# A change to a kernel

A Trainium2 kernel in raw Bass. Each change is traced through the code before it is run; then its result is given, and at the end why.

## The inputs

From the reference program:

~~~python
D_MODEL = 1024
BATCH = 1
SEQ = 256
DEPTH = 2
N_A = DEPTH // 2
N_B = DEPTH - N_A
HEAD_DIM = 64
CHUNK = 128
N_SG = 12
SG_WIDTH = N_SG * HEAD_DIM
DIL_PAIRS = ((128, 1), (512, 4), (2048, 16))
HEADS_PER_DIL = 4
N_DIL_HEADS = HEADS_PER_DIL * len(DIL_PAIRS)
DIL_Q_WIDTH = N_DIL_HEADS * HEAD_DIM
DIL_OUT_WIDTH = HEADS_PER_DIL * HEAD_DIM
N_MEM = 256
MEM_HEADS = 4
MEM_WIDTH = MEM_HEADS * HEAD_DIM
N_EXPERTS = 16
N_EXPERT_GROUPS = 4
EXPERTS_PER_GROUP = N_EXPERTS // N_EXPERT_GROUPS
TOP_K = 2
D_EXPERT = 1024
MOE_BLOCK = 128
ALPHA = (2 * DEPTH) ** 0.25
BETA = (8 * DEPTH) ** -0.25
LN_EPS = 1e-5
ATT_SCALE = 1.0 / math.sqrt(HEAD_DIM)
RET_HEADS = 8
RET_DK = 64
RET_DV = 128
RET_CHUNK = 128
RET_THETA = 10000.0
DSA_HEADS = 8
DSA_DIM = 64
ROT_DIM = DSA_DIM // 4
ROPE_THETA = 500000.0
IDX_HEADS = 4
IDX_DIM = 64
TOPK_MAX = 256
Q_BLOCK = 128
RWKV_HEADS = 8
RWKV_DIM = 64
DECAY_LORA = 64
AAA_LORA = 64
GATE_LORA = 128
RWKV_GN_EPS = 64e-5
D_FF = 2816
RMS_EPS = 1e-6
def setup_inputs(seed=0):
    out = dict(first_inputs(seed))
    for name, value in second_inputs(seed + 1).items():
        if name != "x":
            out[name + "_2"] = value
    return out
def setup_inputs(seed=0):
    import zlib
    import numpy as np
    out = dict(_drawn_inputs(seed))
    spreads = {}
    factors = {'sg_ln_g': 7.659,
     'sg_ln_b': 3.231,
     'norm_ffa_2': 2.7,
     'rwkv_w2_2': 8.0,
     'rwkv_a0_2': 2.848,
     'rwkv_k_k_2': 26.378,
     'rwkv_k_a_2': 5.21,
     'rwkv_ln_w_2': 16.819,
     'rwkv_ln_b_2': 23.986,
     'norm_ffb_2': 4.198,
     'norm_final_2': 22.842}
    for name, (base, spread) in spreads.items():
        noise = np.random.default_rng([zlib.crc32(name.encode()), seed]).standard_normal(out[name].shape)
        drawn = base * np.exp(spread * noise) if base else spread * noise
        out[name] = __import__('jax').numpy.asarray(drawn.astype(out[name].dtype))
    for name, factor in factors.items():
        out[name] = (out[name] * factor).astype(out[name].dtype)
    return out
~~~

## The kernel

This version passes the check below. Parts that the changes do not touch are left out, as marked.

~~~python
from contextlib import ExitStack
import math
import numpy as np
import concourse.bass as bass
from concourse import mybir
F32 = mybir.dt.float32
F32R = mybir.dt.float32r
I32 = mybir.dt.int32
ALU = mybir.AluOpType
ACT = mybir.ActivationFunctionType
AX = mybir.AxisListType
P = 128
D = 1024
KC = D // P
SEQ = 256
T = SEQ // P
LAYERS = 2
HD = 64
SG = 768
N_SG = SG // HD
# ... lines 21 to 28 left out
RH, RDV = 8, 128
# ... lines 30 to 34 left out
CH = 64
ALPHA = (2 * LAYERS) ** 0.25
LN_EPS, RMS_EPS, GN_EPS = 1e-5, 1e-6, 64e-5
SCALE = 1.0 / math.sqrt(HD)
# ... lines 39 to 41 left out
DECAY = math.exp(-0.5)
# ... lines 43 to 46 left out
BANKS = 4
# ... lines 48 to 77 left out
def constants():
# ... lines 79 to 82 left out
    one["ident"] = np.eye(P, dtype=f)
    one["before"] = (s < t).astype(f)
    one["ones"] = np.ones((P, P), f)
    one["zeros"] = np.zeros((P, P), f)
    one["iota"] = np.broadcast_to(np.arange(CAP, dtype=f) + 1, (P, CAP))
    one["causal_qp"] = (s <= t).astype(f)
    q = (i[:, None, None] + P * np.arange(T)[None, :, None])
    k = np.arange(SEQ)[None, None, :]
    one["reldist"] = (k - q).astype(f).reshape(P, -1)
    for d in DILATIONS:
        ok = (k <= q) & ((q - k) % d == 0) & ((q - k) // d <= DIL_WINDOW)
# ... lines 94 to 103 stand in the diff
    m = 1
    while m < CH:
        lv.append(((sc // (2 * m) == tc // (2 * m)) & (sc % (2 * m) < m) & (tc % (2 * m) >= m)).astype(f))
        m *= 2
    two["levels"] = np.concatenate(lv, 1)
    two["ident_chunk"] = (sc == tc).astype(f)
    two["ones"] = np.ones((P, P), f)
    two["headsum"] = ((s // HD) == (t // HD)).astype(f)
    gam = np.log(1.0 - 2.0 ** (-5.0 - np.arange(RH, dtype=np.float64)))
    rel = np.arange(SEQ)[None, None, :] - i[:, None, None]
    dec = np.where(rel >= 0, np.exp(gam[None, :, None] * np.maximum(rel, 0)), 0.0) * HD ** -0.5
    two["decay"] = dec.astype(f).reshape(P, -1)
# ... lines 116 to 139 left out
    def next(self, k=1):
        self.n += k
        return self.value(self.n)
# ... lines 143 to 147 left out
    def take(self):
        place, turn = self.n % self.size, self.n // self.size
        self.n += 1
        return place, turn
# ... lines 152 to 154 left out
def build(nc, a, out, regions=("A", "moe0", "B", "moe1", "two"), layers_two=LAYERS):
    (c1_at, _), (c2_at, _) = constants()
    NC = max(max(v[1] for v in c1_at.values()), max(v[1] for v in c2_at.values()))
    with ExitStack() as ctx:
        def sb(name, shape, dt=F32):
            return ctx.enter_context(nc.sbuf_tensor(name, shape, dt))
# ... lines 161 to 169 left out
        XT, XH = sb_twice("x_chan", [P, KC, SEQ])
        H, H_parts = sb_twice("h_tok", [P, T, D])
        GB = sb("norm_gain_bias", [P, 2, D])
        C = sb("tables", [P, NC + 512])
        ARENA = 21760
        W, W_parts = sb_twice("arena", [P, ARENA])
        ps = ctx.enter_context(nc.psum_tensor("psum", [P, 8, 512], F32))
# ... lines 177 to 194 left out
        def tab(at, name, *shape):
            lo, hi = at[name]
            v = C[:, lo:hi]
            if shape:
                v = v.rearrange("p (a b) -> p a b", b=shape[-1])
            return v
        ident = tab(c1_at, "ident")
# ... lines 202 to 210 left out
        SEMS = {r: stage_semaphores("_" + r, slots) for r, slots in RING_OF.items()}
        s_full, s_free, s_slot, s_acc_full, s_acc_free, s_used, s_v2p, s_a2p, s_v2a, s_a2v = SEMS["A"]
        def use(semaphores):
            nonlocal s_full, s_free, s_slot, s_acc_full, s_acc_free, s_used, s_v2p, s_a2p, s_v2a, s_a2v
            s_full, s_free, s_slot, s_acc_full, s_acc_free, s_used, s_v2p, s_a2p, s_v2a, s_a2v = semaphores
# ... lines 216 to 223 left out
        s_factors = sem("dilated_factors_known")
        s_room = sem("arena_free_for_experts")
# ... lines 226 to 232 stand in the diff
            def __init__(self, eng, name):
                self.e, self.name = eng, name
                self.jobs, self.pieces = Ring(RING_OF["A"]), Ring(BANKS)
                self.next_high, self.in_high = 0, {}
                self.c = {k: Counter(s) for k, s in
                          (("acc", s_acc_full), ("accf", s_acc_free), ("v2p", s_v2p), ("a2p", s_a2p),
                           ("v2a", s_v2a), ("a2v", s_a2v), ("nb", s_nb), ("aj", s_aj),
                           ("hi", s_hi), ("split", s_split),
                           ("gates", s_gates), ("half", s_half), ("x", s_x), ("root", s_root_known), ("exp", s_exp))}
                for k, s in s_load.items():
# ... lines 243 to 302 left out
            def skip(self, k=1):
                self.pieces.n += k
            def take(self):
                return self.pieces.take()[0]
            def filled(self):
                return self.pieces.value((self.pieces.n - 1) // BANKS + 1)
            def emptied(self):
                return self.pieces.value((self.pieces.n - 1) // BANKS + 1)
            def read_out(self, n):
                return self.pieces.value(n // BANKS + 2)
        class Tensor(Engine):
            def pad(self):
                while self.pieces.n % BANKS:
                    b = self.take()
                    self.e.wait_ge(s_free[b], self.emptied())
                    self.e.nop().then_inc(s_full[b], 1)
                while self.jobs.n % self.jobs.size:
                    self.jobs.take()
            def mm(self, *args, **kw):
                return nc.tensor.matmul(*args, **kw)
            def transposes(self, blocks):
                b = self.take()
                self.e.wait_ge(s_free[b], self.emptied())
                for lo, src, rows, cols in blocks:
                    last = nc.tensor.transpose(ps[0:cols, b, lo:lo + rows], src, ident[0:rows, 0:rows])
                last.then_inc(s_full[b], 1)
                return b
# ... lines 330 to 413 left out
        class Lanes(Engine):
            def other_jobs(self, k):
                self.jobs.n += k
            def sync(self):
                self.e.drain()
            def pad(self, owner=False):
                while self.pieces.n % BANKS:
                    if owner:
                        b = self.take()
                        self.e.wait_ge(s_full[b], self.filled())
                        self.e.nop().then_inc(s_free[b], 1)
# ... lines 425 to 430 left out
        def tiny(*shape):
            size = int(np.prod(shape))
            lo = tiny_at[0]
            tiny_at[0] += size
            assert tiny_at[0] <= 1200
            r = small[:, lo:lo + size]
            if len(shape) == 2:
                r = r.rearrange("p (a b) -> p a b", b=shape[1])
            elif len(shape) == 3:
                r = r.rearrange("p (a b c) -> p a b c", b=shape[1], c=shape[2])
            return r
        lay = Layout()
# ... lines 443 to 448 left out
        CAT_L, X_L, MEM_H, MEM_L = (view(lo, KC, SEQ, of=W_parts) for lo in (3584, 5632, 0, 7680))
        special = lay.at
        UG, SGW, SWT = lay(T, 2 * SG), lay(N_SG, P), lay(N_SG, P)
        lay = Layout(special)
        QT, KT, VV = lay(6, SEQ), lay(6, SEQ), lay(T, SG)
        SBUFF, BIAS = lay(2, T, SEQ), lay(2, T, SEQ)
        lay = Layout(after_mem)
# ... lines 456 to 465 left out
        def of_table(lo):
            return C[:, lo:lo + 2 * D].rearrange("p (k n) -> p k n", n=D)
# ... lines 468 to 471 left out
        LSUM, MX, NMX, RCP = (tiny(DIL_HEADS, T) for _ in range(4))
        ST, MVAR, RSTD = tiny(T, 12, 6)[:, :, 0:4, :], tiny(T, 2), tiny(T)
# ... lines 474 to 481 stand in the diff
        WR_FLAT = WR.rearrange("p k n -> p (k n)")
        LOGIT_PARTS = sb("logit_parts", [P, SEQ])
        BR = tiny(EXPERTS)
        LG, PR, SEL, E01, GATES, POS, PSEL = (tiny(T, EXPERTS) for _ in range(7))
        GSUM, PAIR, TOP_GROUP = tiny(T, 12), tiny(T, 4), tiny(T, 8)
        GATHER_COLS = tiny(LAYERS * 2, KC)
        WORK, WORK2, TOP = tiny(T, 24), tiny(T, 24), tiny(T, 8)
        CNT = tiny(8)
        POS2, GT2 = tiny(T, 2), tiny(T, 2)
        LSE, LW = tiny(DIL_HEADS, T), tiny(DIL_HEADS, T)
        LM, LS4 = tiny(DIL_OUT, T), tiny(DIL_OUT, T)
        NPASS = sb("n_passes", [1, 1], I32)
# ... lines 494 to 510 left out
        pe, v, s, g, sp = (Tensor(nc.tensor, "pe"), Lanes(nc.vector, "v"), Lanes(nc.scalar, "s"),
                           Relay(nc.gpsimd, "g"), Stream(nc.sync, "sp"))
# ... lines 513 to 515 left out
        def copy_channels(en, mine, dst, n_chunks, gain=None, bias=None):
            for i, c in enumerate(range(0, n_chunks, 2)):
# ... lines 518 to 523 left out
                for j in range(m):
                    src, o = ps[:, b, j * SEQ:(j + 1) * SEQ], dst[:, c + j, :]
                    if gain is not None:
# ... lines 527 to 529 left out
                        else:
                            last = nc.scalar.activation(o, src, ACT.Identity, scale=gain[:, c + j:c + j + 1],
                                                        bias=bias[:, c + j:c + j + 1])
# ... lines 533 to 544 left out
        def pe_turn_tokens(src=H, ready=None, between=None, ahead=0, turns=0):
# ... lines 546 to 548 left out
            banks = [pe.take() for _ in range(KC // 2)]
# ... lines 550 to 565 left out
        def chunk_ready(entry, k):
            if k % 2 == 0:
                pe.e.wait_ge(s_free[(entry + k // 2) % BANKS], pe.read_out(entry + k // 2))
# ... lines 569 to 578 left out
        def v_scores(heads, probs, bias=None, settle=True):
# ... lines 580 to 601 left out
        def s_scores(heads, probs, bias=False):
            for h in heads:
                if bias:
# ... lines 605 to 607 left out
                    for t in range(T):
                        last = nc.scalar.activation(probs[:, h, t, :], BUF["scores"][:, i, t, :], ACT.Exp,
                                                    bias=NMX[:, h, t:t + 1], accum_out=LSUM[:, h, t:t + 1])
                    last.then_inc(s_a2v, 1)
                else:
# ... lines 613 to 615 left out
                    for t in range(T):
                        last = nc.scalar.activation(probs[:, h, t, :], ps[:, b, t * SEQ:(t + 1) * SEQ], ACT.Exp,
                                                    bias=NMX[:, h, t:t + 1], scale=SCALE,
# ... lines 619 to 706 left out
        def s_load_gb(gain, bias, n, wait=True):
# ... lines 708 to 722 left out
        def copy_piece(en, dst):
            b = en.take()
            en.e.wait_ge(s_full[b], en.filled())
            if en is s:
                nc.scalar.activation(dst, heads2(b), ACT.Copy).then_inc(s_free[b], 1)
            else:
                nc.vector.tensor_copy(dst, heads2(b)).then_inc(s_free[b], 1)
        def v_take_acc(dst):
            v.e.wait_ge(s_acc_full, v.c["acc"].next())
            nc.vector.tensor_copy(dst, ps[:, 4, :].rearrange("p (c n) -> p c n", n=SEQ)).then_inc(s_acc_free, 1)
# ... lines 733 to 758 left out
        def v_add_experts(l, between=None):
# ... lines 760 to 770 left out
            for t in range(T):
# ... lines 772 to 777 left out
                nc.vector.bn_aggr(MVAR[:, t, :], ST[:, t, 0:2, :]).then_inc(s_v2a, 1)
# ... lines 779 to 785 left out
        def pe_a():
            pe.e.wait_ge(s_load["ident"], 16)
            pe_keep_busy(9)
            pe.e.wait_ge(s_load["mem"], 16)
            pe.to_channels(H, KC)
            mem, x = (MEM_H, MEM_L), (XH, X_L)
            pe_chan(mem, 0)
            pe.e.wait_ge(s_load["x"], 16)
# ... lines 794 to 797 left out
            pe.e.wait_ge(s_free[done % BANKS], pe.read_out(done))
            for i in range(2 * SG // BLK):
# ... lines 800 to 804 left out
                if i == 1:
                    pe.e.wait_ge(s_load["sgw"], 32)
                    for i4 in range(2):
# ... lines 808 to 815 stand in the diff
            pe.e.wait_ge(s_v2p, pe.c["v2p"].next())
            for i in range(3):
# ... lines 818 to 825 left out
            pe.e.wait_ge(s_free[(q_piece) % BANKS], pe.read_out(q_piece))
# ... lines 827 to 849 left out
            for n in (pe.pieces.n - 2, pe.pieces.n - 1):
                pe.e.wait_ge(s_free[n % BANKS], pe.read_out(n))
        def s_a():
            s.e.dma_start(C[:, 0:P], a["tables1"][:, 0:P]).then_inc(s_load["ident"], 16)
# ... lines 854 to 883 left out
            for i in range(LAYERS):
                for j, x in enumerate((a["ln1_g"], a["ln1_b"])):
                    s.e.dma_start(GATHER_COLS[:, 2 * i + j, :].rearrange("p (j k) -> p j k", k=2),
                                  x[i].rearrange("(j q k) -> q j k", q=P, k=2)).then_inc(s_load["route_bias_cols"], 16)
# ... lines 888 to 891 left out
        def v_a():
# ... lines 893 to 905 left out
            v.e.wait_ge(s_load["tables1"], 16)
            def masked(i):
                b = v.take()
                v.e.wait_ge(s_full[b], v.filled())
                for j in range(4):
                    last = nc.vector.tensor_tensor(SWT[:, i * 4 + j, :], ps[:, b, j * P:(j + 1) * P],
                                                   tab(c1_at, "causal_qp"), ALU.mult)
# ... lines 913 to 916 left out
            v.skip()
            masked(2)
# ... lines 919 to 925 stand in the diff
            v.e.wait_ge(s_load["gb"], 32)
            v_norm(UG[:, :, SG:2 * SG], SG, LN_EPS, GB[:, 0, 0:SG], GB[:, 1, 0:SG])[-1].then_inc(s_v2p, 1)
# ... lines 928 to 946 left out
            nc.vector.nop().then_inc(s_v2p, 1)
# ... lines 948 to 974 left out
        def sp_a():
            sp.blocks(a["w_mem_k"][0], 0, MEM_W)
            sp.e.dma_start(H[:, :, :], a["mem"].rearrange("(t p) n -> p t n", p=P)).then_inc(s_load["mem"], 16)
            sp.blocks(a["w_mem_v"][0], 0, MEM_W)
            sp.e.dma_start(X[:, :, :], a["x"].rearrange("(t p) n -> p t n", p=P)).then_inc(s_load["x"], 16)
            sp.blocks(a["w_in_a"], 0, (RAW - 2) * BLK)
            sp.e.dma_start(C[:, P:a["tables1"].shape[1]], a["tables1"][:, P:]).then_inc(s_load["tables1"], 16)
            sp.e.dma_start(SGW[:, :, :], a["sg_w"].rearrange("g p q -> p g q")).then_inc(s_load["sgw"], 16)
            sp.e.dma_start(SGBR[:, :], a["sg_b"]).then_inc(s_load["sgw"], 16)
            sp.e.dma_start(WR[:, :, :], a["w_router"].rearrange("(k p) n -> p k n", p=P)).then_inc(s_load["router"], 16)
            sp.e.dma_start(BR[:, :], a["b_router"].partition_broadcast(P)).then_inc(s_load["route_bias_cols"], 16)
# ... lines 986 to 991 stand in the diff
            sp.blocks(a["w_out_a"], 0, D)
        slopes = [float(2.0 ** (-8.0 * (h + 1) / DIL_HEADS)) for h in range(DIL_HEADS)]
# ... lines 994 to 996 left out
        def pe_score_pair(p, q, k):
            banks = []
            for _ in range(2):
                banks.append(pe.take())
                pe.e.wait_ge(s_free[banks[-1]], pe.emptied())
            for t in range(T):
                for i, h in enumerate((2 * p, 2 * p + 1)):
                    last = pe.mm(ps[:, banks[i], t * SEQ:(t + 1) * SEQ], q(h)[:, t * P:(t + 1) * P], k(h),
                                 start=True, stop=True)
                    if t == T - 1:
                        last.then_inc(s_full[banks[i]], 1)
# ... lines 1008 to 1012 left out
        def pe_value_pair(p, turned, out, val, probs):
            for n in turned:
                pe.e.wait_ge(s_free[n % BANKS], pe.read_out(n))
# ... lines 1016 to 1019 left out
        def pe_b():
# ... lines 1021 to 1028 left out
            pe.e.wait_ge(s_free[q_piece % BANKS], pe.read_out(q_piece))
# ... lines 1030 to 1035 left out
            for n in k_pieces:
                pe.e.wait_ge(s_free[n % BANKS], pe.read_out(n))
            def score(p):
                pe_score_pair(p, lambda h: QT[rows_of(h), h // 2, :], lambda h: KT[rows_of(h), h // 2, :])
            def values(p, turned):
                if p % 2 == 0:
                    done = v_pieces[p // 2]
                    pe.e.wait_ge(s_free[done % BANKS], pe.read_out(done))
# ... lines 1044 to 1059 left out
            def memory_values(heads, pieces):
                for h, n in zip(heads, pieces):
                    pe.e.wait_ge(s_free[n % BANKS], pe.read_out(n))
# ... lines 1063 to 1119 left out
        def s_b():
# ... lines 1121 to 1124 left out
            gain, bias = norm_col("ln2_g", 0), norm_col("ln2_b", 0)
            for c in range(0, KC, 2):
                b = s.take()
                s.e.wait_ge(s_full[b], s.filled())
                for j in range(2):
                    last = nc.scalar.activation(XH[:, c + j, :], ps[:, b, j * SEQ:(j + 1) * SEQ], ACT.Identity,
                                                scale=gain[:, c + j:c + j + 1], bias=bias[:, c + j:c + j + 1])
# ... lines 1132 to 1191 left out
        def v_b():
# ... lines 1193 to 1196 left out
            gain, bias = norm_col("ln2_g", 0), norm_col("ln2_b", 0)
# ... lines 1198 to 1279 left out
            sums = [LSE[:, d * 4:(d + 1) * 4, :] for d in range(3)]
# ... lines 1281 to 1354 left out
        def pe_moe(l):
# ... lines 1356 to 1404 left out
            def step(j, opened, act, spares=(None, None)):
                rows = []
# ... lines 1407 to 1425 left out
            def half_step(half, opened):
                rows = []
# ... lines 1428 to 1512 left out
        def s_moe(l):
# ... lines 1514 to 1546 left out
            for k in range(4):
                gain, bias = (GATHER_COLS[:, 2 * l + x, k:k + 1] for x in range(2))
                last = nc.scalar.activation(XG[:, k, :], ps[:, b, k * P:(k + 1) * P], ACT.Identity,
                                            scale=gain, bias=bias)
# ... lines 1551 to 1560 left out
        def v_moe(l):
# ... lines 1562 to 1717 left out
            for k in range(4):
                gain, bias = (GATHER_COLS[:, 2 * l + x, 4 + k:5 + k] for x in range(2))
# ... lines 1720 to 1863 left out
        PV = tiny(PV_N)
        PV_BOTH = tiny(LAYERS * PV_STEP)
        OMMU, OMKA = tiny(RW_CHUNKS), tiny(4)
# ... lines 1867 to 1873 stand in the diff
        lay = Layout()
        AH, AL, XL = (lay(n, SEQ, of=W_parts) for n in (D_FF // P, D_FF // P, KC))
        FSIL, FTMP, RATE = lay(2, SEQ), lay(2, SEQ), lay(SEQ)
        HALF_RATE = tiny(T)
        HIGH = [ring_parts[:, RAW + i, :] for i in range(HIGHS)] + [H_parts.rearrange("p t n -> p (t n)")]
        lay = Layout()
# ... lines 1880 to 1883 left out
        RVT, RGT, QKT, STM, RO = lay(T, D), lay(T, D), lay(KC, SEQ), lay(4, 384), lay(T, D)
# ... lines 1885 to 1887 left out
        lay = Layout(branch)
        DCT = lay(KC, SEQ)
        IS, RL, WORKD, MASK = lay(T, SEQ), lay(T, SEQ), lay(T, SEQ), lay(T, SEQ)
        DPRB, DSB, DPTR = lay(DH, T, SEQ), lay(2, T, SEQ), lay(4, T, SEQ)
# ... lines 1892 to 1899 stand in the diff
        NGT = VCM.rearrange("p a b -> p (a b)").rearrange("p (t n) -> p t n", t=T)
# ... lines 1901 to 1907 stand in the diff
        YTS, MTMPS = YO, view(7680, T, BLK)
        GATES_S = [view(lo, T, BLK) for lo in (15360, 15872, 4608, 5120)]
        YOH, YOL = view(11264, 4, SEQ, of=W_parts), view(12288, 4, SEQ, of=W_parts)
        GATES_W = view(4096, T, D)
        AM, YM = view(4096, 2 * WH, CH), view(14336, 2 * WH, CH)
# ... lines 1913 to 1918 stand in the diff
        def v_rms(between=None):
            for t in range(T):
# ... lines 1921 to 1926 left out
        def s_rate(t):
# ... lines 1928 to 1930 left out
            nc.scalar.activation(RSTD[:, t:t + 1], SS[:, t:t + 1], ACT.Sqrt, bias=EPS[:, :],
                                 scale=1.0 / D).then_inc(s_root_known, 1)
# ... lines 1933 to 1967 left out
        def pe_tok(act, entry=None, first_inc=None, late=None):
# ... lines 1969 to 1971 left out
            for t in range(T):
                for k in range(KC):
                    if entry is not None and t == 0:
                        chunk_ready(entry, k)
                    if late is not None and t == 0 and k == KC - 2:
                        pe.e.wait_ge(s_free[late % BANKS], pe.read_out(late))
# ... lines 1978 to 2001 left out
        def s_high(dst, gain, n_chunks=KC, first=0):
            for c in range(first, n_chunks, 2):
                b = s.take()
                s.e.wait_ge(s_full[b], s.filled())
                for j in range(2):
                    last = nc.scalar.activation(dst[:, c + j, :], ps[:, b, j * SEQ:(j + 1) * SEQ], ACT.Copy,
                                                scale=1.0 if gain is None else gain[:, c + j:c + j + 1])
                last.then_inc(s_a2v, 1)
        def v_low(dst, high, gain, n_chunks=KC, first=0):
# ... lines 2011 to 2080 left out
        def s_ffn(gain, ahead=None):
# ... lines 2082 to 2085 left out
            for i in range(FF_STEPS):
# ... lines 2087 to 2089 left out
                for j in range(2):
# ... lines 2091 to 2093 left out
                    s.e.wait_ge(s_v2a, s.c["v2a"].next())
                    nc.scalar.activation(FSIL[:, j, :], FTMP[:, j, :], ACT.Silu).then_inc(s_a2v, 1)
# ... lines 2096 to 2103 left out
        def v_ffn(gain, ahead=None):
# ... lines 2105 to 2107 left out
            for i in range(FF_STEPS):
# ... lines 2109 to 2112 left out
                banks = []
# ... lines 2114 to 2121 left out
                for j, (b, full) in enumerate(banks):
                    v.e.wait_ge(s_full[b], full)
                    nc.vector.tensor_tensor(FTMP[:, j, :], ps[:, b, 0:SEQ], RATE[:, :], ALU.mult).then_inc(s_v2a, 1)
                v.sync()
                for j, (b, _) in enumerate(banks):
                    v.e.wait_ge(s_a2v, v.c["a2v"].next())
# ... lines 2128 to 2142 left out
            nc.vector.nop().then_inc(s_acc_free, 1)
# ... lines 2144 to 2164 left out
            sp.load(wo[(FF_STEPS - 1) * BLK:, :], 2, D)
        def s_params(l):
# ... lines 2167 to 2173 stand in the diff
                for l in range(LAYERS):
                    lo = l * PV_STEP + at
                    s.e.dma_start(ROWS[lo:lo + n, :], a[name + "_2"][l:l + 1, :].rearrange("o (c p) -> (o c) p", p=P))\
                        .then_inc(s_load["rows"], 16)
                at += n
        def pe_params():
            pe.e.wait_ge(s_load["rows"], 16 * LAYERS * len(PV_ROWS))
            pe.transposes([(0, ROWS[:, :], P, P)])
        def v_params():
            b = v.take()
            v.e.wait_ge(s_full[b], v.filled())
            nc.vector.tensor_copy(PV_BOTH[:, :], ps[:, b, 0:LAYERS * PV_STEP]).then_inc(s_free[b], 1)
# ... lines 2186 to 2198 left out
        def s_merge_retention():
            for n in range(4):
                s_ahead(18 + 2 * n, 19 + 2 * n)
                if n >= 2:
                    s.e.wait_ge(s_free[(s.pieces.n - 3) % BANKS], s.read_out(s.pieces.n - 3))
                b = s.take()
                s.e.wait_ge(s_full[b], s.filled())
                nc.scalar.activation(GATEB[:, n % 2], heads2(b), ACT.Sigmoid).then_inc(s_free[b], 1)
                s.skip()
        def v_merge_retention(n):
# ... lines 2209 to 2211 left out
            v.e.wait_ge(s_free[(v.pieces.n - 2) % BANKS], v.read_out(v.pieces.n - 2))
# ... lines 2213 to 2218 left out
        def pe_merge_sparse(n):
            pe_tok((XH, XLM))
            sparse_slot[0] = pe.gemm_tok(YTS, kc=4, col=(n % 2) * BLK, width=2 * BLK,
                                         slot=sparse_slot[0] if n % 2 else None)
        def s_merge_sparse(n):
            b = s.take()
            s.e.wait_ge(s_full[b], s.filled())
            nc.scalar.activation(GATES_S[n], heads2(b), ACT.Sigmoid).then_inc(s_free[b], 1)
# ... lines 2227 to 2232 left out
        def v_merge_sparse(n):
            v.skip()
            b = v.take()
            v.e.wait_ge(s_full[b], v.filled())
            v.e.wait_ge(s_free[(v.pieces.n - 2) % BANKS], v.read_out(v.pieces.n - 2))
            v_add_gated(n, b, GATES_S[n], MTMPS[:, :, :])
            v.sync()
# ... lines 2240 to 2334 left out
        def s_retention():
# ... lines 2336 to 2348 left out
            for h0 in range(0, RH, 2):
                b = s.take()
                s.e.wait_ge(s_full[b], s.filled())
                dst = RO[:, :, h0 * RDV:(h0 + 2) * RDV].rearrange("p t (h n) -> p t h n", h=2)
# ... lines 2353 to 2509 left out
        def v_sparse():
# ... lines 2511 to 2545 left out
            def softmax_head(h):
# ... lines 2547 to 2555 left out
                nc.vector.tensor_scalar(NMX[:, h, :], MX[:, h, :], -1.0, None, ALU.mult).then_inc(s_v2a, 1)
# ... lines 2557 to 2578 left out
            nc.vector.nop().then_inc(s_acc_free, 1)
        def g_sparse():
            g.skip(4 + IH)
            g_merge_retention()
            g.skip(2)
# ... lines 2584 to 2590 stand in the diff
            pe.e.wait_ge(s_v2p, pe.c["v2p"].next())
            for c in range(0, n_chunks, 2):
# ... lines 2593 to 2615 left out
        def v_rates_of_tokens(first, second, op1, op2):
# ... lines 2617 to 2620 left out
            nc.vector.nop().then_inc(s_v2a, 1)
        def v_reciprocal_of_rates():
            v.e.wait_ge(s_a2v, v.c["a2v"].next())
# ... lines 2624 to 2627 left out
        def pe_rwkv():
# ... lines 2629 to 2643 left out
            pe.e.wait_ge(s_acc_free, pe.c["accf"].peek())
            pe_merge_sparse(0)
# ... lines 2646 to 2662 stand in the diff
                for j in range(2):
# ... lines 2664 to 2679 stand in the diff
            pe.e.wait_ge(s_v2p, pe.c["v2p"].next())
            for x in (BK[:, 0], BK[:, 1], VCM):
                for t in range(T):
                    pe.transposes([(c * P, x[:, c, t * P:(t + 1) * P], P, P) for c in range(4)])
            for h in range(WH):
                b = pe.take()
                pe.e.wait_ge(s_free[b], pe.emptied())
                for i in range(2):
                    for n in range(N_CH):
                        tok = slice(n * CH, (n + 1) * CH)
# ... lines 2690 to 2704 left out
            def settled(k=2):
                for n in range(k):
                    pe.e.wait_ge(s_free[(pe.pieces.n - 1 - n) % BANKS], pe.read_out(pe.pieces.n - 1 - n))
# ... lines 2708 to 2712 left out
            for lv in range(1, n_levels):
                pe.e.wait_ge(s_v2p, pe.c["v2p"].next())
                y_at = {}
                for i in (0, WH):
                    if x_at[i] % BANKS != pe.pieces.n % BANKS:
                        pe.e.wait_ge(s_free[x_at[i] % BANKS], pe.read_out(x_at[i]))
                    y_at[i] = product(AM, XM, i)
                for i in (0, WH):
                    pe.e.wait_ge(s_free[y_at[i] % BANKS], pe.read_out(y_at[i]))
# ... lines 2722 to 2748 left out
            for n in range(N_CH):
# ... lines 2750 to 2752 left out
                if n:
# ... lines 2754 to 2768 left out
                    pe.e.wait_ge(s_free[(pe.pieces.n - 3) % BANKS], pe.read_out(pe.pieces.n - 3))
                    pe.e.wait_ge(s_free[(pe.pieces.n - 2) % BANKS], pe.read_out(pe.pieces.n - 2))
# ... lines 2771 to 2801 left out
            pe_headsum_of_tokens(TMP)
            gate_products(4)
# ... lines 2804 to 2810 stand in the diff
            nc.scalar.activation(LR[0:64, 0, :], LR[0:64, 0, :], ACT.Tanh)
            nc.scalar.activation(LR[:, 1, :], LR[:, 1, :], ACT.Sigmoid).then_inc(s_a2p, 1)
# ... lines 2813 to 2847 stand in the diff
            s_ahead(37)
            for i in range(3):
# ... lines 2850 to 2884 left out
            for i in range(2):
                s.e.wait_ge(s_v2a, s.c["v2a"].next())
                nc.scalar.activation(flat(YOH[:, 2 * i:2 * i + 2, :]), flat(YO[:, 2 * i:2 * i + 2, :]),
                                     ACT.Copy).then_inc(s_a2v, 1)
            s_part_high()
        def v_shifted_channels(c):
            dst = [WR_[:, c] for c in range(4)] + [WK_[:, c] for c in range(4)] + [VCM[:, c] for c in range(4)] \
# ... lines 2892 to 2904 left out
        def v_rwkv():
# ... lines 2906 to 2909 left out
            nc.vector.nop().then_inc(s_v2a, 1)
            for c in range(4):
                nc.vector.tensor_scalar(KKN[:, c], WK_[:, c], pv("rwkv_k_k")[:, c:c + 1], None, ALU.mult)
            v.sync()
            nc.vector.tensor_tensor(TMP[:, :, :], KKN[:, :, :], KKN[:, :, :], ALU.mult).then_inc(s_v2p, 1)
# ... lines 2915 to 2933 stand in the diff
                                        ALU.mult, ALU.add)
            v.sync()
            nc.vector.tensor_tensor(WK_[:, :, :], WK_[:, :, :], AR[:, 0], ALU.mult)
            v.sync()
            nc.vector.tensor_tensor(AR[:, 1], WK_[:, :, :], WR_[:, :, :], ALU.mult)
            v.sync()
# ... lines 2940 to 2957 stand in the diff
            nc.vector.tensor_copy(PC[:, :, :], PI.rearrange("p c (n j) -> p c n j", j=CH)[:, :, :, CH - 1])
            v.sync()
            nc.vector.tensor_tensor(BK[:, 0], BK[:, 0], IPI[:, :, :], ALU.mult).then_inc(s_v2p, 1)
            v_ahead(35)
            v_merge_sparse(2)
            v_merge_sparse(3)
# ... lines 2964 to 3055 left out
            nc.vector.nop().then_inc(s_v2p, 1)
# ... lines 3057 to 3069 left out
            for c in range(0, 4, 2):
                b = v.take()
                v.e.wait_ge(s_full[b], v.filled())
                for j in range(2):
                    y = YO[:, c + j]
                    last = nc.vector.scalar_tensor_tensor(y, y, pv("rwkv_ln_w")[:, c + j:c + j + 1],
# ... lines 3076 to 3078 left out
            for c in (0, 2):
                nc.vector.tensor_tensor(YO[:, c:c + 2, :], YO[:, c:c + 2, :], BON[:, c:c + 2, :], ALU.add).then_inc(s_v2a, 1)
            for c in (0, 2):
                v.e.wait_ge(s_a2v, v.c["a2v"].next())
                nc.vector.tensor_tensor(YOL[:, c:c + 2, :], YO[:, c:c + 2, :], f32(YOH[:, c:c + 2, :]),
                                        ALU.subtract).then_inc(s_v2p, 1)
            v_part_low()
        def g_rwkv():
# ... lines 3087 to 3095 stand in the diff
            g.skip(6 + WH + 2 + 6 * (n_levels - 2) + 4 + 4 + 6 * N_CH - 4 + 5)
        def pe_two():
            pe.stage("two")
            for l in range(layers_two):
# ... lines 3100 to 3105 left out
                pe.e.wait_ge(s_load["tables2"], 16)
# ... lines 3107 to 3118 left out
        def s_two():
# ... lines 3120 to 3122 left out
            for l in range(layers_two):
                if l == 0:
                    s_ffn_early()
                s_ffn(pv("norm_ffa"), lambda: s_ahead(0, 1))
                if l == 0:
                    s.e.dma_start(C[:, P:a["tables2"].shape[1]], a["tables2"][:, P:]).then_inc(s_load["tables2"], 16)
                    s.e.dma_start(GB[:, 0, :], a["norm_final_2"].partition_broadcast(P)).then_inc(s_load["gb"], 16)
                s_params(l)
                s_rms()
# ... lines 3132 to 3138 stand in the diff
                s_ffn_early()
                s.skip(4)
                s_root_table()
                s_ffn(pv("norm_ffb"), s_ffn_early if l + 1 < layers_two else None)
            s_rms()
        def v_two():
            v.stage("two")
# ... lines 3146 to 3150 left out
            v.e.wait_ge(s_load["gb"], 160)
# ... lines 3152 to 3158 left out
            for l in range(layers_two):
# ... lines 3160 to 3164 left out
                v.e.wait_ge(s_load["tables2"], 16)
# ... lines 3166 to 3181 left out
                nc.vector.nop().then_inc(s_free[b], 1)
                v_ffn(pv("norm_ffb"), (lambda: early_and_params(l + 1)) if l + 1 < layers_two else None)
            v.e.wait_ge(s_load["gb"], 176)
# ... lines 3185 to 3271 left out
    (_, tables1), (_, tables2) = constants()
# ... lines 3273 to 3290 left out
~~~

## The check

Each version is built for the chip and then run in the instruction-level simulator with its race detector on. The run must end, and the outputs must be finite and agree with the reference within bounds. A version can fail by a data race, a semaphore race, a deadlock, NaN or inf, wrong values, a read of memory that it has not written, or a refusal by the build. The simulator fills memory that was never written with NaN and refuses most reads of bytes that still belong to an earlier tile.

## Change 1, to the kernel above

~~~diff
--- before.py
+++ after.py
@@ -94,10 +94,7 @@
         one[f"dil{d}"] = np.where(ok, 0.0, NEG).astype(f).reshape(P, -1)
     two = {}
     two["ident"] = one["ident"]
-    same = (s // CH) == (t // CH)
-    strict = ((s < t) & same).astype(f)
-    incl = ((s <= t) & same).astype(f)
-    two["cumulate"] = np.concatenate([strict, incl], 1)
+    two["within_chunk"] = np.broadcast_to((np.arange(SEQ) % CH != 0).astype(f), (P, SEQ))
     sc, tc = s % CH, np.arange(CH)[None, :]
     two["chunk_masks"] = np.concatenate([sc < tc, sc <= tc] * 4, 1).astype(f)
     lv = []
@@ -226,7 +223,7 @@
         s_gained = sem("gain_and_bias_read")
         s_spare = [sem(f"spare_rows_loaded{i}") for i in range(SPARES)]
         s_load = {n: sem(f"loaded_{n}") for n in
-                  ("norms", "x", "mem", "tables1", "tables2", "ident", "sgw", "router", "route_bias_cols", "gb", "rows", "lora", "w0")}
+                  ("norms", "x", "mem", "tables1", "tables2", "ident", "sgw", "router", "route_bias_cols", "gb", "rows", "lora")}
         s_out = sem("stored")
         block = ctx.enter_context(nc.Block())
         class Engine:
@@ -474,8 +471,9 @@
         EPS, LNEPS, READY = tiny(1), tiny(1), tiny(1)
         SGB = tiny(N_SG)
         NORMS = (("ln1_g", 0), ("ln1_b", 0), ("ln1_g", 1), ("ln1_b", 1), ("ln2_g", 0), ("ln2_b", 0))
-        NORM_COLS = tiny(len(NORMS) * KC)
-        NORM_ROWS = sb("norm_rows", [len(NORMS) * KC, P])
+        NORM_N, W0_N = len(NORMS) * KC, LAYERS * 4
+        NORM_COLS = tiny(NORM_N + W0_N)
+        NORM_ROWS = sb("norm_rows", [NORM_N + W0_N, P])
         TOP2, LOW2, BEST = tiny(T * GROUPS, 2), tiny(T * GROUPS, 2), tiny(T * GROUPS)
         SGBR = sb("sg_bias_rows", [N_SG, P])
         WR = sb("router_weights", [P, KC, EXPERTS])
@@ -808,8 +806,8 @@
                         pe.transposes([(j * P, SGW[:, i4 * 4 + j, :], P, P) for j in range(4)])
                 if i == 2:
                     pe.transposes([(j * P, SGW[:, 8 + j, :], P, P) for j in range(4)])
-                    pe.e.wait_ge(s_load["norms"], 16 * len(NORMS))
-                    pe.transposes([(0, SGBR[:, :], N_SG, P), (64, NORM_ROWS[:, :], len(NORMS) * KC, P)])
+                    pe.e.wait_ge(s_load["norms"], 16 * (len(NORMS) + 1))
+                    pe.transposes([(0, SGBR[:, :], N_SG, P), (64, NORM_ROWS[:, :], NORM_N + W0_N, P)])
             pe_chan(x)
             q_piece = pe.pieces.n - 1
             pe_chan(mem)
@@ -919,7 +917,7 @@
             b = v.take()
             v.e.wait_ge(s_full[b], v.filled())
             nc.vector.tensor_copy(SGB[:, :], ps[:, b, 0:N_SG])
-            nc.vector.tensor_copy(NORM_COLS[:, :], ps[:, b, 64:64 + len(NORMS) * KC]).then_inc(s_free[b], 1)
+            nc.vector.tensor_copy(NORM_COLS[:, :], ps[:, b, 64:64 + NORM_N + W0_N]).then_inc(s_free[b], 1)
             for _ in range(4):
                 v_part_low()
             v.skip(3)
@@ -986,6 +984,8 @@
             for i, (name, l) in enumerate(NORMS):
                 sp.e.dma_start(NORM_ROWS[i * KC:(i + 1) * KC, :], a[name][l:l + 1, :].rearrange("o (c p) -> (o c) p", p=P))\
                     .then_inc(s_load["norms"], 16)
+            sp.e.dma_start(NORM_ROWS[NORM_N:NORM_N + W0_N, :], a["rwkv_w0_2"].rearrange("l (c p) -> (l c) p", p=P))\
+                .then_inc(s_load["norms"], 16)
             sp.blocks(a["w_in_a"], (RAW - 2) * BLK, 2 * SG + MEM_W)
             sp.blocks(a["w_mem_k"][1], 0, MEM_W)
             sp.blocks(a["w_mem_v"][1], 0, MEM_W)
@@ -1867,7 +1867,6 @@
         SS = tiny(T)
         ROWS = sb("parameter_rows", [P, P])
         LORA, G2 = GB[:, 1, 0:512], GB[:, 1, 512:1024]
-        W0B = C[:, NC:NC + 512]
         PC = tiny(4, 4)
         RSS = tiny(T, RH)
         WI = tiny(T, IH)
@@ -1892,8 +1891,8 @@
         TOP8, RCP_TOK = tiny(T, 8), tiny(T, DH)
         RATES = view(branch + KC * SEQ, 2, SEQ)
         lay = Layout()
-        WR_, WK_, LR, WA, KKN, LWT, PI, IPI = (lay(4, SEQ), lay(4, SEQ), lay(2, SEQ), lay(4, SEQ), lay(4, SEQ),
-                                               lay(T, 512), lay(4, SEQ), lay(4, SEQ))
+        WR_, WK_, LR, WA, KKN, LW_, PI, IPI = (lay(4, SEQ), lay(4, SEQ), lay(2, SEQ), lay(4, SEQ), lay(4, SEQ),
+                                               lay(4, SEQ), lay(4, SEQ), lay(4, SEQ))
         MT = view(0, 2 * WH, 4 * CH)
         lay = Layout(8192)
         VCM = lay(4, SEQ)
@@ -1901,7 +1900,7 @@
         WG, BON, AR, BK = lay(4, SEQ), lay(4, SEQ), lay(2, 4, SEQ), lay(2, 4, SEQ)
         TOK = [lay(T, 512), view(5632, T, 512), view(6656, T, 512)]
         lay(KC, SEQ)
-        PEX = lay(4, SEQ)
+        CUM = lay(4, SEQ)
         UT = lay(T, 512)
         TMP = UT.rearrange("p t n -> p (t n)").rearrange("p (a b) -> p a b", b=SEQ)
         YO, SST = lay(4, SEQ), lay(4, HD)
@@ -1913,6 +1912,8 @@
         XM = BK[:, 0].rearrange("p a b -> p (a b)").rearrange("p (i n) -> p i n", n=CH)
         lo = 8192 + (1 + 1 + 1 + 2 + 2 + 3) * 1024
         XTM = view(lo, 2 * WH, CH)
+        def decay_bias(l):
+            return NORM_COLS[:, NORM_N + 4 * l:NORM_N + 4 * (l + 1)]
         def pv(name, n=None):
             lo = PV_AT[name]
             return PV[:, lo:lo + PV_ROWS[name]]
@@ -2167,7 +2168,6 @@
             s.e.dma_start(LORA[0:64, :], of_layer("rwkv_w2_2", l)).then_inc(s_load["lora"], 16)
             s.e.dma_start(LORA[64:128, :], of_layer("rwkv_a2_2", l)).then_inc(s_load["lora"], 16)
             s.e.dma_start(G2[:, :], of_layer("rwkv_g2_2", l)).then_inc(s_load["lora"], 16)
-            s.e.dma_start(W0B[:, :], a["rwkv_w0_2"][l].partition_broadcast(P)).then_inc(s_load["w0"], 16)
         def s_load_rows():
             at = 0
             for name, n in PV_ROWS.items():
@@ -2584,7 +2584,7 @@
             g.freed()
             g.skip(2 * DH - 2 + 2)
             g.c["acc"].n += 1
-        masks, cumulate = tab(c2_at, "chunk_masks"), tab(c2_at, "cumulate")
+        masks, within_chunk = tab(c2_at, "chunk_masks"), tab(c2_at, "within_chunk")
         head_sum = tab(c2_at, "headsum")
         ones2 = tab(c2_at, "ones")
         def pe_headsum(src, n_chunks=4):
@@ -2646,17 +2646,17 @@
             pe_headsum_of_tokens(TMP)
             pe.e.wait_ge(s_load["lora"], pe.c["l_lora"].next(3))
             pe.e.wait_ge(s_a2p, pe.c["a2p"].next())
-            for t in range(T):
-                b = pe.take()
-                pe.e.wait_ge(s_free[b], pe.emptied())
-                pe.mm(ps[:, b, :], LR[0:64, 0, t * P:(t + 1) * P], LORA[0:64, :], start=True, stop=True).then_inc(s_full[b], 1)
-                b = pe.take()
-                pe.e.wait_ge(s_free[b], pe.emptied())
+            for c in (0, 2):
+                banks = []
+                for _ in range(2):
+                    banks.append(pe.take())
+                    pe.e.wait_ge(s_free[banks[-1]], pe.emptied())
                 for j in range(2):
-                    c = 2 * t + j
-                    last = pe.mm(ps[:, b, j * SEQ:(j + 1) * SEQ], LORA[64:128, c * P:(c + 1) * P],
-                                 LR[64:128, 0, :], start=True, stop=True)
-                last.then_inc(s_full[b], 1)
+                    for x, rows in enumerate((slice(0, 64), slice(64, 128))):
+                        last = pe.mm(ps[:, banks[x], j * SEQ:(j + 1) * SEQ], LORA[rows, (c + j) * P:(c + j + 1) * P],
+                                     LR[rows, 0, :], start=True, stop=True)
+                        if j:
+                            last.then_inc(s_full[banks[x]], 1)
             for c in range(0, 4, 2):
                 b = pe.take()
                 pe.e.wait_ge(s_free[b], pe.emptied())
@@ -2664,16 +2664,8 @@
                     last = pe.mm(ps[:, b, j * SEQ:(j + 1) * SEQ], G2[:, (c + j) * P:(c + j + 1) * P],
                                  LR[:, 1, :], start=True, stop=True)
                 last.then_inc(s_full[b], 1)
-            pe.e.wait_ge(s_a2p, pe.c["a2p"].next(T))
-            for c in range(4):
-                b = pe.take()
-                pe.e.wait_ge(s_free[b], pe.emptied())
-                for t in range(T):
-                    last = pe.mm(ps[:, b, t * 2 * P:(t + 1) * 2 * P], LWT[:, t, c * P:(c + 1) * P], cumulate,
-                                 start=True, stop=True)
-                last.then_inc(s_full[b], 1)
+            pe_merge_sparse(1)
             pe_to_heads(RSS)
-            pe_merge_sparse(1)
             pe_headsum(AR[:, 1])
             pe_merge_sparse(2)
             pe_merge_sparse(3)
@@ -2804,7 +2796,7 @@
             pe_to_heads(RSS)
             gate_products(12)
             pe.e.wait_ge(s_v2p, pe.c["v2p"].next())
-        def s_rwkv():
+        def s_rwkv(l):
             s.skip(6)
             s_ahead(*range(27, 34))
             s.e.wait_ge(s_v2a, s.c["v2a"].next())
@@ -2813,35 +2805,27 @@
             s_merge_sparse(0)
             s_ahead(34)
             s.skip()
-            for t in range(T):
-                s.skip()
-                s.e.wait_ge(s_v2a, s.c["v2a"].next(2 if t == 0 else 1))
-                nc.scalar.activation(LWT[:, t, :], LWT[:, t, :], ACT.Sigmoid).then_inc(s_a2p, 1)
-                b = s.take()
-                s.e.wait_ge(s_full[b], s.filled())
-                for j in range(2):
-                    c = 2 * t + j
-                    last = nc.scalar.activation(WA[:, c, :], ps[:, b, j * SEQ:(j + 1) * SEQ], ACT.Sigmoid,
-                                                bias=pv("rwkv_a0")[:, c:c + 1])
-                last.then_inc(s_free[b], 1)
+            for c0 in (0, 2):
+                for dst, bias in ((LW_, decay_bias(l)), (WA, pv("rwkv_a0"))):
+                    b = s.take()
+                    s.e.wait_ge(s_full[b], s.filled())
+                    for j in range(2):
+                        c = c0 + j
+                        last = nc.scalar.activation(dst[:, c, :], ps[:, b, j * SEQ:(j + 1) * SEQ], ACT.Sigmoid,
+                                                    bias=bias[:, c:c + 1])
+                    last.then_inc(s_free[b], 1)
             for c in range(0, 4, 2):
                 b = s.take()
                 s.e.wait_ge(s_full[b], s.filled())
                 nc.scalar.activation(flat(WG[:, c:c + 2, :]), ps[:, b, :], ACT.Copy).then_inc(s_free[b], 1)
+            s.e.wait_ge(s_v2a, s.c["v2a"].next())
             nc.scalar.activation(RSS[:, :, :], RSS[:, :, :], ACT.Sqrt).then_inc(s_a2v, 1)
-            def by_token_tile(x, c):
-                return x[:, c, :].rearrange("p (t n) -> p t n", t=T)
-            for c in range(4):
-                b = s.take()
-                s.e.wait_ge(s_full[b], s.filled())
-                sums = ps[:, b, :].rearrange("p (t m n) -> p m t n", t=T, m=2)
-                nc.scalar.activation(by_token_tile(PI, c), sums[:, 1], ACT.Exp, scale=-DECAY)
-                nc.scalar.activation(by_token_tile(IPI, c), sums[:, 1], ACT.Exp, scale=DECAY)
-                nc.scalar.activation(by_token_tile(PEX, c), sums[:, 0], ACT.Exp, scale=-DECAY).then_inc(s_free[b], 1)
-            s.skip(2)
+            s.e.wait_ge(s_v2a, s.c["v2a"].next())
+            nc.scalar.activation(PI[:, :, :], CUM[:, :, :], ACT.Exp, scale=-DECAY)
+            nc.scalar.activation(IPI[:, :, :], CUM[:, :, :], ACT.Exp, scale=DECAY).then_inc(s_a2v, 1)
             s_merge_sparse(1)
             s_ahead(35)
-            s.skip(2)
+            s.skip(2 + 2)
             s_merge_sparse(2)
             s_ahead(36)
             s_merge_sparse(3)
@@ -2915,19 +2899,17 @@
             v_ahead(33)
             v_merge_sparse(0)
             v_rates_of_tokens(1.0, 1e-24, ALU.mult, ALU.max)
-            v.e.wait_ge(s_load["w0"], v.c["l_w0"].next())
-            rates = v.pieces.n + 1
-            for t in range(T):
-                b = v.take()
-                v.e.wait_ge(s_full[b], v.filled())
-                nc.vector.tensor_tensor(LWT[:, t, :], ps[:, b, :], W0B[:, :], ALU.add).then_inc(s_free[b], 1)
-                v.sync()
-                nc.vector.nop().then_inc(s_v2a, 1)
-                v.skip()
+            decays = v.pieces.n
+            v.skip(4)
             v_ahead(34)
-            v.skip(6)
+            v.skip(2)
+            for n in (decays, decays + 2):
+                v.e.wait_ge(s_free[n % BANKS], v.read_out(n))
+            for c in range(4):
+                last = nc.vector.tensor_tensor_scan(CUM[:, c, :], within_chunk, LW_[:, c, :], 0.0, ALU.mult, ALU.add)
+            last.then_inc(s_v2a, 1)
             v_reciprocal_of_rates()
-            for n in (rates, rates + 2):
+            for n in (decays + 1, decays + 3):
                 v.e.wait_ge(s_free[n % BANKS], v.read_out(n))
             for c in range(4):
                 nc.vector.tensor_scalar(AR[:, 0, c], WA[:, c], pv("rwkv_k_a")[:, c:c + 1], OMKA[:, c:c + 1],
@@ -2940,18 +2922,22 @@
             for c in range(4):
                 last = nc.vector.tensor_scalar(AR[:, 1, c], AR[:, 1, c], pv("rwkv_r_k")[:, c:c + 1], None, ALU.mult)
             last.then_inc(s_v2p, 1)
+            v_merge_sparse(1)
             for c in range(0, 4, 2):
                 b = v.take()
                 v.e.wait_ge(s_full[b], v.filled())
                 kk = flat(KKN[:, c:c + 2])
                 nc.vector.tensor_tensor(kk, kk, ps[:, b, :], ALU.mult).then_inc(s_free[b], 1)
-            v_merge_sparse(1)
             for c in range(0, 4, 2):
                 b = v.take()
                 v.e.wait_ge(s_full[b], v.filled())
                 nc.vector.tensor_tensor(flat(BON[:, c:c + 2]), ps[:, b, :], flat(VCM[:, c:c + 2]),
                                                ALU.mult).then_inc(s_free[b], 1)
-            nc.vector.tensor_tensor(AR[:, 0], PEX[:, :, :], KKN[:, :, :], ALU.mult)
+            v.e.wait_ge(s_a2v, v.c["a2v"].next())
+            v.sync()
+            by_chunk = [x.rearrange("p c (n j) -> p (c n) j", j=CH) for x in (AR[:, 0], PI, KKN)]
+            nc.vector.tensor_tensor(by_chunk[0][:, :, 1:CH], by_chunk[1][:, :, 0:CH - 1], by_chunk[2][:, :, 1:CH], ALU.mult)
+            nc.vector.tensor_copy(by_chunk[0][:, :, 0:1], by_chunk[2][:, :, 0:1])
             nc.vector.tensor_tensor(AR[:, 1], PI[:, :, :], WR_[:, :, :], ALU.mult)
             nc.vector.tensor_tensor(BK[:, 0], KKN[:, :, :], WA[:, :, :], ALU.mult)
             nc.vector.tensor_tensor(BK[:, 1], WK_[:, :, :], IPI[:, :, :], ALU.mult)
@@ -3087,9 +3073,9 @@
             for _ in range(6):
                 g.freed()
             g_merge_sparse(0)
-            g.skip(1 + 6 + 4 + 2)
+            g.skip(1 + 6)
             g_merge_sparse(1)
-            g.skip(2)
+            g.skip(2 + 2)
             g_merge_sparse(2)
             g_merge_sparse(3)
             n_levels = int(math.log2(CH))
@@ -3132,7 +3118,7 @@
                 s_high(XH, pv("norm_mix"))
                 s_retention()
                 s_sparse()
-                s_rwkv()
+                s_rwkv(l)
                 s_merge_rwkv()
                 s_high(XH, None)
                 s_ahead(41, 42)
~~~

### Trace

1. Hunks in order.
- Constants: `cumulate` (256 columns) becomes `within_chunk` (256 columns).
- Semaphores: `w0` dropped from `s_load`.
- `NORM_COLS` and `NORM_ROWS` go from 48 to 56 entries.
- `pe_a`: wait of 16*7; the transpose covers 56 rows.
- `v_a`: copies psum columns 64:120.
- `sp_a`: one more DMA into rows 48..55.
- `W0B` removed; `LWT`→`LW_`, `PEX`→`CUM`; `decay_bias(l)` added; the W0 load dropped.
- `pe_rwkv`: channel-major lora, cumulate matmuls removed, `pe_merge_sparse(1)` moved up.
- `s_rwkv(l)`, `v_rwkv` and `g_rwkv` follow; the call site passes `l`.

2. Constants. `(np.arange(SEQ) % CH != 0)` gives 0 at tokens 0, 64, 128 and 192, else 1. The removed `same`, `strict` and `incl` are not used in the printed remainder, where the levels use `sc` and `tc`. The table width is unchanged, so `C` and its offsets stay. `v_two` waits `s_load["tables2"]` before the mixers, which orders the new reader.

3. Bias columns. The view of `rwkv_w0_2` as `"l (c p) -> (l c) p"` with p=128 gives 2*4 = 8 rows of 128, filling rows 48..55. All seven DMAs add 16 each, and PE waits for 112, the full sum, so no partial count is used. The transpose writes `ps[0:128, b, 64:120]` with a 56x56 identity, inside one bank and clear of columns 0..11. The copy takes 64:120 into 56 columns. `decay_bias(1)` is columns 52..55, layer 1, chunks 0..3. Right.

4. Does `assert tiny_at[0] <= 1200` survive 8 more words? Some allocations are left out, so the total cannot be formed. The visible ones come to a little below 1200 if the parameter step is 64. This stays a small residual doubt. `NORM_ROWS` grows in partitions only.

5. Arena places. The first layout gives `WR_` 0, `WK_` 1024, `LR` 2048, `WA` 2560, `KKN` 3584, `LW_` 4608..5632, `PI` 5632, `IPI` 6656..7680. `lay(T, 512)` and `lay(4, SEQ)` are both 1024 words, so nothing moves. `CUM` holds PEX's words 18432..19456. `GATES_S[2]` and `[3]` are 4608 and 5120, on top of `LW_`: can ScalarE write gate 2 before the scan has read `LW_`? `s_merge_sparse(2)` follows `s.e.wait_ge(s_v2a, ...)`, which the last scan increments. Ordered. `XTM` overlays `CUM`; VectorE waits for `s_a2v` from the second Exp before its products, so later writes there come after both Exp reads.

6. PE pieces, counted from the rates' head sum as 0: LW0=1, WA0=2, LW1=3, WA1=4, G=5,6, gate=7, product=8, heads=9,10, bonus=11,12. The loop takes two banks, x=0 (rows 0:64) into `banks[0]` and x=1 (rows 64:128) into `banks[1]`. The Trainium skill warns that different row tiles must not write one bank at the same time; here each row tile has its own bank. Within a bank, j=0 and j=1 are one row tile on disjoint columns, and a second start clears bits, not data, so the first half survives. The increment is on j=1, and matmuls complete in order.

7. ScalarE pieces. `s.skip()` passes 0; the loop takes 1 (LW_, c=0,1), 2 (WA), 3 (LW_, c=2,3), 4 (WA), matching PE. Gates take 5,6. `s_merge_sparse(1)` takes 7. Then `s.skip(2 + 2)` replaces four cumulate pieces plus two, then two; with the four gone, the totals agree. GpSimd: 1+6 before the merge, 2+2 after. Agrees.

8. VectorE pieces. After the rates, `decays` is 1; `skip(4)` and `skip(2)` reach 7. Waits on `decays` and `decays + 2` are pieces 1 and 3, the LW_ ones; `decays + 1` and `+3` are 2 and 4, the WA ones. `v_merge_sparse(1)` skips 7 and takes 8, the KKN loop 9,10, the bonus loop 11,12. All match.

9. Semaphore totals. v2a: formerly one rates nop plus two LWT nops against `next(2)` and `next(1)`; now one rates nop plus one scan against two `next()`. a2p: `next(T)` goes with the two LWT increments. a2v: Sqrt once, Exp once; VectorE takes one in `v_reciprocal_of_rates` and one before the products. Each of these pairs has one ordered producer.

10. Removed waits. The old s_full wait before PEX also told VectorE nothing; VectorE formerly learned of PI, IPI and PEX through some other path, now through the explicit a2v wait. The Sqrt's wait for the rates used to ride on `next(2)`; the explicit `s.e.wait_ge` before it replaces that.

11. Could the moved merge deadlock? PE piece 7 needs 3 freed (ScalarE), 8 needs 4 (ScalarE), 9 and 10 need 5 and 6 (ScalarE), and 11 needs gate 7, freed after Exp, which needs only the scan. The scan needs pieces 1 and 3. Piece 12 needs 8, freed in `v_merge_sparse(1)`, which VectorE now issues before taking 9..12. That merge needs PE 8 and gate 7, neither of which needs 12. The v2p order, reciprocal then bonus, stays ahead of the merge. The inside of `s_ahead` is left out, but 34, 35, 36 keep their order around the merges.

12. The scan. `tensor_tensor_scan(CUM, within_chunk, LW_, 0.0, mult, add)` computes state = mask*state + LW_, so token 64 restarts at its own value: an inclusive sum per chunk. Both inputs are SBUF at partition 0, fp32. No quadrant mismatch.

13. Products. Exclusive decay at j is `PI[j-1]` for j=1..63, and 1 at j=0. `by_chunk` merges c (stride 256) with n (stride 64) into 16 groups. The multiply fills 1..63, and the copy fills column 0 from KKN: all of `AR[:, 0]` written. Is KKN fresh? `v.sync()` stands after the KKN multiply. A same-engine read needs more than program order, and the drain supplies it. AR[:, 1] is overwritten only after pieces 11 and 12 are full, so PE has read it. The sync before `BK[:, 0]*IPI` remains.

14. Magnitude: sums stay at most 64, so exp(DECAY*64) is about e^39, finite in fp32 and the same range as before.

15. Weighing. No fault follows from the printed lines. The riskiest new access is VectorE's read of `LW_` through the scan, with gate 2 later overwriting that place; it is closed by the `s_free` waits on `decays` and `decays + 2` and by the `last.then_inc(s_v2a, 1)` that ScalarE awaits. Residual doubt lies in the small-tile budget and the omitted helpers. The forecast is a pass.

Verdict before the run: it passes the check (chance of passing: 87 in 100).

### Result

The version passed the check. It also gave the right result on a Trainium2 chip.

## Why change 1 passed

A near version failed with a data race:

~~~text
RaceCondition: Single-core race (core 0)
READ(arena) without proper synchronization with prior op WRITE(arena) which is DVE instruction #1010, but this READ is only synchronized with DVE instructions through #1009.
Prior Instruction I-18181 : DVE TensorTensor wait:S[piece_full3_two]>=30 out=[dt.float32@arena_set+3584:[[21760, 128], [1, 512]]] in=[dt.float32@arena_set+3584:[[21760, 128], [1, 512]], dt.float32@psum_set+1536:[[4096, 128], [1, 512]]] op=AluOpType.mult  update:S[piece_free3_two]++1
[cut]
~~~

From that version to this one:

~~~diff
--- before.py
+++ after.py
@@ -2935,4 +2935,5 @@
                                                ALU.mult).then_inc(s_free[b], 1)
             v.e.wait_ge(s_a2v, v.c["a2v"].next())
+            v.sync()
             by_chunk = [x.rearrange("p c (n j) -> p (c n) j", j=CH) for x in (AR[:, 0], PI, KKN)]
             nc.vector.tensor_tensor(by_chunk[0][:, :, 1:CH], by_chunk[1][:, :, 0:CH - 1], by_chunk[2][:, :, 1:CH], ALU.mult)
~~~

The easiest place to break was VectorE's exclusive-decay product, which reads `KKN` soon after VectorE itself has rewritten it. In the old order `v_merge_sparse(1)` stood between the KKN multiplies and the read of KKN, and its body contains `v.sync()`, a drain. This change moves that merge ahead of the KKN loop. From there to the products only the BON loop and an `s_a2v` wait remain. That wait answers ScalarE's second Exp, which depends on the earlier scan, so it says nothing about the KKN writes.

The near version lacked only the added `v.sync()`. Its message names as writer DVE #1010, a multiply in place at `arena_set+3584` over 512 words with a PSUM input. That is the first half of `KKN`, which the layout places at 3584. The reader is cut off; likely it is the first `by_chunk` multiply, ordered only through #1009. The passing version drains before that read.

The deciding rule comes from the message, and the Trainium skill agrees: a same-engine read after a write is not made safe by program order, while a drain instruction waits until the engine is idle. The skill also says that one intervening VectorE operation removed the measured staleness, and the BON multiplies intervene, so harm from the near version on a chip is unclear and not run.

The trace in hindsight. The forecast was right. Step 13 decided it: "`v.sync()` stands after the KKN multiply", and the drain orders that read.

Step 10 is false at "The old s_full wait before PEX also told VectorE nothing". PE reached the old bonus pieces only after waiting for all four banks that the Exps had freed, so VectorE's `s_full` waits in the BON loop carried that order. Step 10 also missed the drain that moved away with `v_merge_sparse(1)`. Step 15 ranked `LW_` as riskiest; the near failure lay at KKN.

The tiny budget in step 4 rested on left-out sizes, and step 11 left `s_ahead` unseen. The result settles both for this version: it builds and ends. It also passed on a chip.

To carry over. When a helper that contains a drain is moved within an engine's stream, check each same-engine read after write that it used to separate. Of an engine's own writes, a wait on another engine's semaphore covers only those which that other engine had waited for.
